# A change to a kernel

A Trainium2 kernel in raw Bass. Each change is traced through the code before it is run; then its result is given, and at the end why.

## The inputs

From the reference program:

~~~python
D_MODEL = 1024
BATCH = 1
SEQ = 256
DEPTH = 2
GRID_W = 64
CTX_LEN = 256
D_MIX = 1024
HEAD_DIM = 64
EPS = 1e-6
A_GROUPS = 4
A_WIDTH = A_GROUPS * HEAD_DIM
CHUNK = 128
B_HEADS = 8
B_KV_HEADS = 2
B_GROUP = B_HEADS // B_KV_HEADS
B_WIDTH = B_HEADS * HEAD_DIM
B_KV_WIDTH = B_KV_HEADS * HEAD_DIM
Q_BLOCK = 128
ATTN_SCALE = HEAD_DIM ** -0.5
ROPE_THETA = 10000.0
HALF_ROT = HEAD_DIM // 2
ROPE_FREQS = HALF_ROT // 2
C_HEADS = 4
C_WIDTH = C_HEADS * HEAD_DIM
M_CHUNK = 128
F_BIAS_LO = 3.0
F_BIAS_HI = 6.0
SPLIT_SIZES = (A_WIDTH, A_WIDTH, A_WIDTH,
               B_WIDTH, B_KV_WIDTH, B_KV_WIDTH, B_WIDTH,
               C_WIDTH, C_WIDTH, C_WIDTH, C_WIDTH, C_WIDTH, 4 * C_HEADS)
D_IN = 3 * A_WIDTH + 2 * B_WIDTH + 2 * B_KV_WIDTH + 5 * C_WIDTH + 4 * C_HEADS
N_MIXERS = 2
N_A_LAYERS = (DEPTH + 1) // 2
N_B_LAYERS = DEPTH // 2
ATTN_SCALE_2 = HEAD_DIM ** -0.5
A_DILATED = ((128, 1), (512, 4), (2048, 16))
A_N_GROUPS = 3
B_HEADS_2 = D_MODEL // HEAD_DIM
def setup_inputs(seed=0):
    out = dict(first_inputs(seed))
    for name, value in second_inputs(seed + 1).items():
        if name != "x":
            out[name + "_2"] = value
    return out
def setup_inputs(seed=0):
    import zlib
    import numpy as np
    out = dict(_drawn_inputs(seed))
    spreads = {}
    factors = {'b_ada': 4.506,
     'g_norm': 5.502,
     'b_s': 8.0,
     'g_q': 8.0,
     'g_k': 8.0,
     'g_head': 8.0,
     'norm_mix_2': 8.0,
     'norm_ffn_2': 4.813,
     'rel_bias_2': 4.696,
     'a_q_norm_2': 8.0,
     'a_k_norm_2': 8.0,
     'b_f_bias_2': 8.0,
     'b_q_norm_2': 8.0,
     'b_k_norm_2': 8.0,
     'router_group_b_2': 7.751,
     'router_expert_b_2': 8.0}
    for name, (base, spread) in spreads.items():
        noise = np.random.default_rng([zlib.crc32(name.encode()), seed]).standard_normal(out[name].shape)
        drawn = base * np.exp(spread * noise) if base else spread * noise
        out[name] = __import__('jax').numpy.asarray(drawn.astype(out[name].dtype))
    for name, factor in factors.items():
        out[name] = (out[name] * factor).astype(out[name].dtype)
    return out
~~~

## The kernel

This version passes the check below. Parts that the changes do not touch are left out, as marked.

~~~python
from contextlib import ExitStack
import numpy as np
import concourse.bass as bass
from concourse import mybir
F32 = mybir.dt.float32
F32R = mybir.dt.float32r
ALU = mybir.AluOpType
ACT = mybir.ActivationFunctionType
AX = mybir.AxisListType
D = 1024
KB = D // 128
T = 4
# ... lines 13 to 19 left out
D_IN = 3344
AU, AV, AZ, BQ, BK, BV, BZ, CQ, CK, CV, CO, CZ, CG = 0, 256, 512, 768, 1280, 1408, 1536, 2048, 2304, 2560, 2816, 3072, 3328
RING = 6
SLOT = 2048
GELU = 0.7978845608028654
N_EXP = 16
CONV = 3
FF = 256
PLACES = ((0,), (0, 1), (1,), (1,))
EXPERTS = [(s, e) for e in range(4) for s in (1, 0, 2, 3)]
MOE_UNITS = [(x, t) for x, (s, _) in enumerate(EXPERTS) for t in PLACES[s]]
MOE_ITEMS = [(0, 0), (0, 1)] + [it for x in range(1, N_EXP) for it in ((x, 0), (x, 1), (x - 1, 2))] + [(N_EXP - 1, 2)]
R_HOT, R_G16, R_LOGITS = 72, 192, 256
CHUNKS = [(3072, 3344), (1024, 1536), (512, 1024), (0, 512), (2048, 2560), (2560, 3072), (1536, 2048)]
CTX_LAST = [(3328, 3344), (1280, 1536), None, None, (2304, 2560), (2560, 2816), None]
VC, VCC, VC2, VG, VNM, VNF, VBS = 0, 8, 16, 24, 40, 56, 72
NVA = 80
K_ID, K_J, K_U, K_L, K_MU, K_ML, K_ONE, K_COS, K_SIN, K_W4, K_EPS, K_D1, K_D2, K_D3, K_H, K_SIDES, K_SUM = \
    0, 128, 256, 384, 512, 640, 768, 896, 1024, 1152, 1156, 1157, 1165, 1168, 1192, 1208, 1210
NK = 1230
# ... lines 40 to 46 stand in the diff
def max_steps(group):
    t0, blocks, _ = group
    return [(t, a) for t in range(2) for a in range(2)] if blocks == 4 else [(None, a) for a in range(2)]
def ring_items():
    items = []
    def chunk(kind, layer, lo, hi):
        for half in range(2):
            items.append((kind, layer, lo, hi, half))
# ... lines 55 to 57 left out
    for n in range(len(CHUNKS)):
        if n + 1 < len(CHUNKS):
            items.append(("win", 0, *CHUNKS[n + 1], 0))
        for kind, layer, c in MODS_BEHIND[0].get(n, ()):
            chunk(kind, layer, c * 512, c * 512 + 512)
        if n + 1 < len(CHUNKS):
            items.append(("win", 0, *CHUNKS[n + 1], 1))
    for c in MODS_DURING[0]:
# ... lines 66 to 75 stand in the diff
        chunk("wout", 1, n * 512, n * 512 + 512)
    for half in range(2):
# ... lines 78 to 94 left out
def build(nc, A, out):
    es = ExitStack()
    with es:
        def sb(name, cols, rows=128):
# ... lines 99 to 104 left out
        XT = sb("XT", KB * 512).rearrange("p (k n) -> p k n", k=KB)
        p_at = nc.sbuf_base
# ... lines 107 to 116 left out
        def split(name, cols, at):
            return nc.alloc_sbuf_tensor_at(name, [128, cols], F32R, offset=at)[:, :]
# ... lines 119 to 127 left out
        K = sb("K", NK)
        VA, VB, VD = sb("VA", NVA), sb("VB", 48), sb("VD", 96)
        vrows = Qf[:, 4000:4384]
        silu_c = sb("silu_c", 40)
        M1 = sb("M1", 96).rearrange("p (l s j) -> p l s j", l=2, s=2)
        M2 = sb("M2", 96).rearrange("p (l j) -> p l j", l=2)
        A1 = sb("A1", 32).rearrange("p (l s j) -> p l s j", l=2, s=2)
# ... lines 135 to 157 left out
        WH = split("WH", 4 * 512, gr_at).rearrange("p (c n) -> p c n", c=4)
        WL = split("WL", RING * SLOT, ring_at).rearrange("p (c n) -> p c n", c=RING)
        XH = split("XH", KB * 512, q_at).rearrange("p (k n) -> p k n", k=KB)
        XL = split("XL", KB * 512, xt_at).rearrange("p (k n) -> p k n", k=KB)
        YP = split("YP", 2 * KB * 256, xt_at).rearrange("p (s k n) -> p s k n", s=2, k=KB)
        ps = es.enter_context(nc.psum_tensor("ps", [128, 4096], F32))[:, :]
        hankel = nc.dram_tensor("hankel", [2, 3, 48, HANKEL], F32).ap()
        def bank(b, lo=0, hi=512):
            return ps[:, b * 512 + lo:b * 512 + hi]
# ... lines 167 to 184 left out
        gtmp = sm(64)
# ... lines 186 to 192 left out
        def S(name):
            if name not in sem:
                sem[name] = es.enter_context(nc.semaphore(name))
            return sem[name]
# ... lines 197 to 199 left out
        items = ring_items()
        for name in ("const_in", "rows_in", "rows_late", "x_in", "oh_in", "chain_dve", "chain_act", "pe_freed", "dve_freed",
                     "vec_T", "vec_cols", "silu_e", "silu_done", "ada_sums", "ada_cols", "mods_done",
                     "sq_sum", "xs", "xs_T", "xt_act", "xt_dve", "proj", "evict", "a2d", "d2a", "p2d", "d2p",
                     "p2a", "a2p", "row_scores", "row_max", "row_sum", "row_log", "max_rows", "max_T", "shift_rows", "scores", "probs",
# ... lines 205 to 211 stand in the diff
        class Count:
            def __init__(self):
                self.n = {}
            def up(self, name, k=1):
                self.n[name] = self.n.get(name, 0) + k
                return self.n[name]
# ... lines 218 to 220 left out
        for it in items:
            flat += [it + item for item in MOE_ITEMS] if it[0] == "moe" else [it]
        index = {}
        for n, it in enumerate(flat):
            index[it] = n
        def slot(n):
            return ring[:, (n % RING) * SLOT:(n % RING + 1) * SLOT]
        def item_ready(eng, n):
            eng.wait_ge(full[n % RING], 16 * fills[n])
        fills, per_slot = [], [0] * RING
        for n, it in enumerate(flat):
            per_slot[n % RING] += 2 if it[0] == "moe" and it[3] < 2 else 1
            fills.append(per_slot[n % RING])
        def dma_item(sp, n):
            it = flat[n]
            s = full[n % RING]
            if it[0] == "bwf":
                src = A["b_w_in_2"][0, :, 3072:3088].rearrange("(k p) n -> p k n", p=128)
# ... lines 239 to 254 stand in the diff
            if kind == "ada2":
                dve_items += 1
                released.append(("dve_freed", dve_items))
                continue
# ... lines 259 to 268 stand in the diff
                    units_at[n] = units
# ... lines 270 to 279 left out
                tiles = T if kind == "wout" and it[1] == 0 else 2
                released.append(("outp", outs + tiles - 1 if it[2] == 0 else outs))
                continue
            else:
                released.append(("w_lo", 48 * it[1] + MOE_ITEMS.index(it[2:4]) + 1))
                continue
            released.append(("proj", units))
# ... lines 287 to 295 stand in the diff
            return acc[:, a % 2, a // 2 % 2, :]
        def ada_cols_at(a):
            return bank(7 - a % 2 if a < 4 else 7, 8 * a, 8 * a + 8)
# ... lines 299 to 311 left out
        def _(sp):
            def free(n):
                for s_, value in used(n):
                    sp.wait_ge(s_, value)
# ... lines 316 to 340 left out
            sp.dma_start(K, A["consts"]).then_inc(S("const_in"), 16)
            while n < len(flat):
# ... lines 343 to 352 left out
                _, layer, x, part = flat[n]
                s, e = EXPERTS[x]
                free(n - RING)
                if (x, part) == (0, 0):
                    sp.wait_ge(S("groups"), layer + 1)
# ... lines 358 to 399 left out
        def block_weights(kind, l, chunks, k, n):
            lo = chunks[n][1]
# ... lines 402 to 415 stand in the diff
        SHIFT1 = [split(f"SHIFT1_{n}", 512, p_at + 4 * (2 * n * D_IN + AV)) for n in range(2)]
# ... lines 417 to 436 left out
        def pool_block2(pool):
# ... lines 438 to 448 left out
            nc.gpsimd.tensor_copy(jrev, K[:, K_J:K_J + 128]).then_inc(S("rounded"), 1)
# ... lines 450 to 462 left out
            nc.gpsimd.tensor_copy(rounded[:, 128:384], K[:, K_MU:K_MU + 256]).then_inc(S("rounded"), 1)
            nc.gpsimd.tensor_copy(both, K[:, K_H:K_H + 16]).then_inc(S("rounded"), 1)
        def act_block2(act, c, link, norm, transposed_rows, evict, from_dve, rstd_small, exponentials, row_sums, row_logs, gate_rows_out, s_):
            def split_x(n, half):
                act.wait_ge(S("xt_act"), 4 * n + 2 * half - 2)
                act.wait_ge(S("xt_dve"), 4 * n + 2 * half - 2)
# ... lines 469 to 647 left out
                        ops = ada_ops("ada2", 1, mod[n // 3])
# ... lines 649 to 832 left out
                ops = (op for ch in chunks for op in ada_ops("ada2", 1, ch))
# ... lines 834 to 1226 left out
        def rows(ap, n):
            return ap.unsqueeze(1).to_broadcast([ap.shape[0], n] + list(ap.shape[1:]))
# ... lines 1229 to 1245 left out
        def _(pool):
            nc.gpsimd.memset(RELB[32:33, :], NEG).then_inc(S("chain_pool"), 1)
            pool.dma_start(RELB[0:32, :], A["rel_bias_2"]).then_inc(S("rel_in"), 16)
# ... lines 1249 to 1253 left out
                           Qf[0:48, 0:6 * HANKEL].rearrange("c (g j) -> c g j", g=6)).then_inc(S("hk_out"), 16)
            pool.wait_ge(S("hk_out"), 16)
# ... lines 1256 to 1266 stand in the diff
            high(0)
            for q in range(56):
# ... lines 1269 to 1275 stand in the diff
                for half, w in enumerate((CQ, CV)):
                    pool.wait_ge(S("bz_tanh"), 2 * l + half + 1)
                    e, x = P[:, tiles, w:w + 256], P[:, tiles, BZ + 256 * half:BZ + 256 * half + 256]
                    nc.gpsimd.tensor_scalar(e, e, 0.5, 0.5, ALU.mult, ALU.add).then_inc(S("chain_pool"), 1)
                    chained += 1
                    pool.wait_ge(S("chain_pool"), chained)
                    nc.gpsimd.tensor_tensor(x, x, e, ALU.mult).then_inc(S("bz_silu"), 1)
# ... lines 1283 to 1290 left out
        def _(act):
# ... lines 1292 to 1315 left out
            act.dma_start(Pf[0:33, 5000:5000 + 3 * HANKEL], A["bucket_onehot"]).then_inc(S("oh_in"), 16)
# ... lines 1317 to 1321 left out
            s_.activation(silu_c[:, 0:24], VA[:, 0:24], ACT.Tanh, scale=0.5).then_inc(S("silu_e"), 1)
            def roots_ready():
                link(s_.activation(warm, eps, ACT.Sqrt))
            def first_rows():
                for t in range(T):
                    act.wait_ge(S(f"x_in_{t}"), 16)
                    link(s_.activation(XS[:, t, :], X[:, t, :], ACT.Square, accum_out=ss[:, t:t + 1]))
                s_.activation(rstd, ss, ACT.Sqrt, scale=1.0 / D, bias=eps).then_inc(S("a2d"), 1)
                from_dve()
                for t in range(T):
                    s_.activation(XS[:, t, :], X[:, t, :], ACT.Identity, scale=rstd[:, t:t + 1]
                                  ).then_inc(S("xs"), 1)
            def normalized_rows(tiles):
                roots_ready()
                for t in tiles:
                    act.wait_ge(S("x_tile"), c.up("x_tile"))
                    link(s_.activation(XS[:, t, :], X[:, t, :], ACT.Square, accum_out=ss[:, t:t + 1]))
                    s_.activation(rstd[:, t:t + 1], ss[:, t:t + 1], ACT.Sqrt, scale=1.0 / D, bias=eps
                                  ).then_inc(S("a2d"), 1)
                    from_dve()
                    s_.activation(XS[:, t, :], X[:, t, :], ACT.Identity, scale=rstd[:, t:t + 1]
                                  ).then_inc(S("xs"), 1)
            def twice_normalized_rows():
                roots_ready()
                for t in LAT:
# ... lines 1347 to 1357 left out
                    s_.activation(XS[:, t, :], y, ACT.Identity, scale=rstd[:, t:t + 1]).then_inc(S("xs"), 1)
            def norm(tiles, scale, shift, mods=0, dst=None):
                normalized_rows(tiles)
                if mods:
                    act.wait_ge(S("mods_done"), mods)
                transposed_rows(tiles, scale, shift, dst)
# ... lines 1364 to 1366 left out
            def transposed_block(k, tiles, scale, shift, dst=None):
                act.wait_ge(S("xs_T"), c.up("xs_T", 2) - 1)
                for s in ((0, 1) if len(tiles) == 4 else (0,)):
                    lo, hi = (256, 512) if s == 0 else (0, 256)
# ... lines 1371 to 1382 stand in the diff
                high(0)
                high(1)
                for k in (2, 4, 6):
                    if k + 2 < KB:
                        transposed_block(k + 2, range(T), scale, shift)
                    high(k)
                    high(k + 1)
            def evict(dst, src):
                u = c.up("evict") - 1
                act.wait_ge(S("proj"), u + 1)
                s_.activation(dst, src(bank(u % 4)), ACT.Copy).then_inc(S("evict"), 1)
            def from_dve():
                act.wait_ge(S("d2a"), c.up("d2a"))
            def tanh(dst, src, scale=0.5):
                s_.activation(dst, src, ACT.Tanh, scale=scale).then_inc(S("a2d"), 1)
            def rstd_small(dst, src, n):
                from_dve()
                s_.activation(dst, src, ACT.Sqrt, scale=1.0 / n, bias=eps).then_inc(S("a2d"), 1)
# ... lines 1401 to 1442 left out
            def attention_block1(l, logs):
                steps = row_steps(l)
                units = sum(blocks for _, blocks, _ in GROUPS[l])
# ... lines 1446 to 1457 left out
                for u in range(units):
# ... lines 1459 to 1464 left out
                    for q, h in logs[each * u:each * u + each]:
                        z = ZM[:, q, 128 * h:128 * h + 128]
                        s_.activation(z, z, ACT.Exp, bias=NMT[:, 4 * q + h:4 * q + h + 1]).then_inc(S("zm_exp"), 1)
            def block1(l):
# ... lines 1469 to 1483 stand in the diff
                    evict(QT[:, a, L[0] * 128:512], lambda b: b[:, L[0] * 128:512])
# ... lines 1485 to 1489 left out
                act.wait_ge(S("evict"), c.at("evict"))
                for half, w in enumerate((CQ, CV)):
                    s_.activation(P[:, L[0]:T, w:w + 256], P[:, L[0]:T, BZ + 256 * half:BZ + 256 * half + 256],
                                  ACT.Tanh, scale=0.5).then_inc(S("bz_tanh"), 1)
                attention_block1(l, [(q, h) for q in range(8) if q % 4 >= 2 or l == 0 for h in range(4)])
                for n in range(len(mlstm_units(l))):
# ... lines 1496 to 1498 left out
                    s_.activation(E[:, n % 2, 0:512], bank(4 + n % 2), ACT.Copy).then_inc(S("z_T_sb"), 1)
                if l == 1:
                    act.dma_start(GF, b128(A["g_final"])).then_inc(S("gf_in"), 16)
# ... lines 1502 to 1515 left out
        def _(dve):
# ... lines 1517 to 1521 left out
            def to(name, ins):
                ins.then_inc(S(name), 1)
                dve.wait_ge(S(name), c.up(name))
            def tt(out_, a, b, op):
                return v.tensor_tensor(out_, a, b, op)
# ... lines 1527 to 1546 left out
            def ada_ops(kind, l, ch):
                b_ = c.up("ada_dve") % 2
                sides = ((0, 0), (1, 8)) if kind == "ada" else ((0, 16),)
# ... lines 1550 to 1566 left out
            def ada(kind, l, ch):
                for _ in ada_ops(kind, l, ch):
                    pass
                ada_cols()
                a = c.up("ada") - 1
                pending.append((kind, l, ch, a, bank(6 + a % 2, 0, 8)))
            def ada_cols():
                if pending:
                    kind, l, ch, a, b = pending.pop()
                    dve.wait_ge(S("ada_cols"), a + 1)
                    src = b.rearrange("p (s j) -> p s j", s=2)
                    if kind == "ada":
                        link(tt(M1[:, l, :, 4 * ch:4 * ch + 4], src,
                                rows(VB[:, l * 24 + 4 * ch:l * 24 + 4 * ch + 4], 2), ALU.add))
# ... lines 1581 to 1595 stand in the diff
                if kind == "ada":
                    for s in range(2):
                        ins = v.scalar_tensor_tensor(A1[:, l, s, :], M1[:, l, s, 8:16], 1.0,
                                                     VA[:, VG + 8 * l:VG + 8 * l + 8], ALU.add, ALU.mult)
                        if s == 0:
                            link(ins)
                else:
                    for s, (at, col) in enumerate(((VNM, 8), (VNF, 32))):
                        ins = v.scalar_tensor_tensor(A2[:, l, s, :], M2[:, l, col:col + 8], 1.0,
                                                     VA[:, at + 8 * l:at + 8 * l + 8], ALU.add, ALU.mult)
                        if s == 0:
                            link(ins)
                to("mods_done", ins)
# ... lines 1609 to 1612 left out
            def norm(tiles, scale, shift, dst=None):
                for k in range(1, KB, 2):
                    transposed_block(k, tiles, scale, shift, dst)
            def transposed_block(k, tiles, scale, shift, dst=None):
                dve.wait_ge(S("xs_T"), c.up("xs_T", 2))
                for s in ((0, 1) if len(tiles) == 4 else (0,)):
                    lo, hi = (256, 512) if s == 0 else (0, 256)
# ... lines 1620 to 1628 stand in the diff
                low(0)
                low(1)
                for k in (2, 4, 6):
                    if k + 2 < KB:
                        transposed_block(k + 3, range(T), scale, shift)
                    low(k)
                    low(k + 1)
# ... lines 1636 to 1756 left out
                ops = (op for ch in chunks for op in ada_ops("ada2", 0, ch))
# ... lines 1758 to 1826 left out
            def twice_inverted(t):
# ... lines 1828 to 1836 left out
                link(v.reciprocal(rstd[:, t - 2:t - 1], rstd[:, t - 2:t - 1]))
# ... lines 1838 to 1860 stand in the diff
                    if l == 0 and k == 0:
                        dve.wait_ge(S("rows_in"), 16 * ROWS_EARLY)
                        link(ts(GQK[:, :, 0:64], GQK[:, :, 0:64], 0.125))
# ... lines 1864 to 1869 stand in the diff
                link(v.tensor_copy(BB, bank(7, 0, 64)))
                to("d2p", tt(Z, LI, BB[:, 0:32], ALU.subtract))
                from_pe()
                to("d2p", v.tensor_copy(Ef[:, 0:512], bank(4)))
# ... lines 1874 to 1913 left out
                dve.wait_ge(S("zm_exp"), 32 + 16 * l)
                dve.wait_ge(S("bz_silu"), 2 * l + 2)
# ... lines 1916 to 1961 left out
            def mlstm(l):
                units = mlstm_units(l)
# ... lines 1964 to 1995 left out
                for n in range(len(units) + 2):
# ... lines 1997 to 2000 left out
                    if n >= 2:
# ... lines 2002 to 2008 stand in the diff
                link(v.tensor_copy(hi.bitcast(F32R), bank(g, 0, HANKEL)[0:48, :]))
                ins = tt(lo.bitcast(F32R), bank(g, 0, HANKEL)[0:48, :], hi, ALU.subtract)
                if g < 2:
                    link(ins)
# ... lines 2013 to 2021 stand in the diff
            dve_block2(dve, c, invert_rstd, link, to, tt, ts, from_act, from_pe, ada_ops, ada_cols, pending, mods, norm, row_max, split_max, columns_of, out_proj, v)
        @block.tensor
        def _(pe):
# ... lines 2025 to 2035 left out
            def ada(sides, to=None):
                a, n = c.up("ada") - 1, c.up("ada_dve")
                pe.wait_ge(S("dve_freed"), 2 * n)
                to = bank(6 + a % 2, 0, 8) if to is None else to
                for s in range(sides):
                    for j in range(4):
# ... lines 2042 to 2051 stand in the diff
                        ins = mm(ada_rows_at(a)[32 * k:32 * k + 32, :], silu_c[:, 4 * half + k:4 * half + k + 32], w[:, k, :],
                                 start=(half == 0), stop=(half == 1))
                    ins.then_inc(S("ada_used"), 1)
            def ada_row_cols(chunks):
# ... lines 2056 to 2067 stand in the diff
                    for t in tiles:
                        if k == 0:
                            pe.wait_ge(S("xs"), c.up("xs"))
                        ins = tp(bank(k, 128 * t, 128 * t + 128), XS[:, t, 128 * k:128 * k + 128])
                    ins.then_inc(S("xs_T"), 1)
                if k == KB - 1:
                    c.up("xt_act", 4)
                    c.up("xt_dve", 4)
                    pe.wait_ge(S("xt_act"), 2)
                    pe.wait_ge(S("xt_dve"), 2)
            def norm_by_tile(tiles):
# ... lines 2079 to 2092 left out
                pe.wait_ge(S("xt_act"), c.up("xt_act", 4))
                pe.wait_ge(S("xt_dve"), c.up("xt_dve", 4))
            def unit(fill):
                u = c.up("proj") - 1
                if u >= 4:
                    pe.wait_ge(S("evict"), u - 3)
                fill(bank(u % 4)).then_inc(S("proj"), 1)
            def project(b, t, its, lo, hi, width, kk=4, lhs=lambda kb, t: XT[:, kb, 128 * t:128 * t + 128], blocks=range(KB)):
                for half, n in enumerate(its):
                    item_ready(pe, n)
                    w = slot(n)[:, 0:kk * width].rearrange("p (k n) -> p k n", k=kk)
                    for k in range(kk):
                        if half * kk + k not in blocks:
                            continue
# ... lines 2107 to 2128 stand in the diff
                        ins.then_inc(S("win_used"), 1)
            def from_dve(n=1):
                pe.wait_ge(S("d2p"), c.up("d2p", n))
# ... lines 2132 to 2146 left out
            def attention_block1(l):
                groups, chunks = GROUPS[l], MODS_DURING[l]
                units = [(g, kb) for g, (_, blocks, _) in enumerate(groups) for kb in range(blocks)]
                steps = row_steps(l)
                def step(n):
                    g, t, a = steps[n]
                    t0, blocks, kv = groups[g]
# ... lines 2154 to 2160 left out
                def transposed_scores(u):
                    g, kb = units[u]
                    t0, _, kv = groups[g]
# ... lines 2164 to 2170 left out
                def values(u):
                    g, kb = units[u]
                    _, blocks, kv = groups[g]
# ... lines 2174 to 2228 left out
            def mlstm(l):
                units, done = mlstm_units(l), 8 * l
# ... lines 2231 to 2234 left out
                def queries_by_keys(n):
                    cols, _, _, _, _ = tile_and_rows(n)
# ... lines 2237 to 2243 left out
                def transposed(n):
                    cols, _, q, d, j = tile_and_rows(n)
# ... lines 2246 to 2258 left out
                def numerators(n):
                    _, t, _, _, _ = tile_and_rows(n)
# ... lines 2261 to 2282 left out
            def block1(l):
                L = list(range(T)) if l == 0 else list(LAT)
                n = len(L)
                pe.wait_ge(S("mods_done"), l + 1)
                if l == 0:
                    norm(range(T), range(6, KB))
# ... lines 2289 to 2310 stand in the diff
                mm(bank(7, 32, 64), ones, LF, start=True, stop=True).then_inc(S("p2d"), 1)
# ... lines 2312 to 2340 left out
                pe.wait_ge(S("evict"), c.at("proj"))
# ... lines 2342 to 2344 left out
                pe.wait_ge(S("bz_silu"), 2 * l + 2)
# ... lines 2346 to 2352 left out
                def y_blocks(kbs):
                    from_dve()
                    for kb in kbs:
                        unit(lambda b: [tp(b[:, 128 * t:128 * t + 128], P[:, t, YB[kb]:YB[kb] + 128]) for t in L][-1])
                y_blocks((0, 1))
# ... lines 2358 to 2378 stand in the diff
            pe_block2(pe, c, mm, tp, ada, norm_by_tile, unit, project, from_dve, head, max_rows_transposed, row_bank, gate_rows, out_proj, gate_sets)
# ... lines 2380 to 2392 left out
        for half, at in ((0, s // 64), (1, s % 64)):
# ... lines 2394 to 2426 left out
def kernel(**inputs):
# ... lines 2428 to 2432 left out
    A = {n: nc.dram_tensor("in_" + n, a.shape, F32, kind="ExternalInput").ap() for n, a in arrays.items()}
# ... lines 2434 to 2437 left out
~~~

## The check

Each version is built for the chip and then run in the instruction-level simulator with its race detector on. The run must end, and the outputs must be finite and agree with the reference within bounds. A version can fail by a data race, a semaphore race, a deadlock, NaN or inf, wrong values, a read of memory that it has not written, or a refusal by the build. The simulator fills memory that was never written with NaN and refuses most reads of bytes that still belong to an earlier tile.

## Change 1, to the kernel above

~~~diff
--- before.py
+++ after.py
@@ -40,7 +40,7 @@
 HANKEL = 384
 DILATION = ((128, 1), (512, 4), (2048, 16))
 MODS_BEHIND = ({0: (('ada', 0, 4), ('ada', 0, 5)), 1: (('ada', 1, 0),), 2: (('ada', 1, 1), ('ada', 1, 2)), 3: (('ada', 1, 3),), 4: (('ada', 1, 4), ('ada', 1, 5))},
-               {0: (('ada2', 0, 3),), 1: (('ada2', 0, 4),), 2: (('ada2', 0, 5),), 3: (('ada2', 0, 6),), 4: (('ada2', 0, 7),), 5: (('ada2', 0, 8),), 6: (('ada2', 0, 9),)})
+               {0: (('ada3', 0, 3),), 1: (('ada3', 0, 4), ('ada3', 0, 5)), 2: (('ada3', 0, 6),), 3: (('ada3', 0, 7), ('ada3', 0, 8)), 4: (('ada3', 0, 9),)})
 MODS_DURING = ((0, 1, 2), (10, 11))
 GROUPS = ([(2, 4, 0), (2, 4, 1), (0, 2, 0), (0, 2, 1)], [(2, 4, 0), (2, 4, 1)])
 UNITS_BLOCK1 = 20
@@ -66,10 +66,14 @@
         chunk("ada2", 0, c * 512, c * 512 + 512)
     for n in range(2):
         chunk("wout", 0, n * 512, n * 512 + 512)
-    for n, (lo, hi) in enumerate(CHUNKS):
-        chunk("win", 1, lo, hi)
+    chunk("win", 1, *CHUNKS[0])
+    for n in range(len(CHUNKS)):
+        if n + 1 < len(CHUNKS):
+            items.append(("win", 1, *CHUNKS[n + 1], 0))
         for kind, layer, c in MODS_BEHIND[1].get(n, ()):
             chunk(kind, layer, c * 512, c * 512 + 512)
+        if n + 1 < len(CHUNKS):
+            items.append(("win", 1, *CHUNKS[n + 1], 1))
     for c in MODS_DURING[1]:
         chunk("ada2", 0, c * 512, c * 512 + 512)
     for n in range(2):
@@ -205,7 +209,7 @@
                      "pv", "o_used", "ones_in", "rounded", "gate_rows", "gate_rows_sb", "yT", "yT_act", "yT_dve", "outp", "hk_ps", "hk_sb", "hk_out", "hk_in",
                      "moe_gu", "moe_exp", "moe_hid", "moe_T", "moe_hT", "w_hi", "w_lo", "w_used", "h_lo", "x_hi", "x_lo",
                      "out_done", "chain_pool", "gf_in", "rel_in", "moe_dve", "vec_in", "ada_used", "ada_rows_sb", "ada_sums_done", "ada_cols0", "x_in_0", "x_in_1", "x_in_2", "x_in_3",
-                     "bz_tanh", "bz_silu", "zm_exp", "b_hi", "b_lo", "b_used", "y_hi", "y_lo", "gains", "xt_hi", "xt_lo", "win_lo", "win_used",
+                     "bz_tanh", "bz_silu", "zm_exp", "b_hi", "b_lo", "b_used", "y_hi", "y_lo", "gains", "xt_hi", "xt_lo", "win_hi", "win_lo", "win_lo1", "win_used",
                      "groups", "perm_T", "perm_T_sb", "px", "px_act", "px_dve", "lf_abs", "lf_ln", "lf", "cums", "cums_sb", "x_tile", "gained", "moe_y", "yg", "y_rows", "logits_T", "logits_sb",
                      "args_exp", "vw", "kv", "states", "qk", "z", "z_T", "z_T_sb", "from_state", "inter", "num", "num_used"):
             S(name)
@@ -239,16 +243,16 @@
                 dst = slot(n)[:, 0:KB * 16].rearrange("p (k n) -> p k n", k=KB)
             else:
                 kind, layer, lo, hi, half = it
-                w = A[{"ada": "w_ada", "ada2": "w_ada_2", "win": "w_in", "wout": "w_out", "awin": "a_w_in_2",
+                w = A[{"ada": "w_ada", "ada2": "w_ada_2", "ada3": "w_ada_2", "win": "w_in", "wout": "w_out", "awin": "a_w_in_2",
                        "awout": "a_w_out_2", "bwin": "b_w_in_2", "bwout": "b_w_out_2"}[kind]]
                 src = w[layer, half * 512:half * 512 + 512, lo:hi].rearrange("(k p) n -> p k n", p=128)
                 dst = slot(n)[:, 0:4 * (hi - lo)].rearrange("p (k n) -> p k n", k=4)
             sp.dma_start(dst, src).then_inc(s, 16)
         released, units, outs, dve_items, ada_items, mixed = [], 0, 0, 0, 0, 0
-        units_at = {}
+        units_at, chunk_units = {}, {}
         for n, it in enumerate(flat):
             kind = it[0]
-            if kind == "ada":
+            if kind in ("ada", "ada3"):
                 ada_items += 1
                 released.append(("ada_used", ada_items))
                 continue
@@ -259,10 +263,11 @@
             first = len(it) < 5 or it[4] == 0
             if kind == "win":
                 if first:
-                    units += T if it[1] == 0 or CTX_LAST[CHUNKS.index(it[2:4])] else 2
-                    if it[1] == 0:
-                        released.append(("win_used", 7 * CHUNKS.index(it[2:4]) + 4))
-                        continue
+                    ch = CHUNKS.index(it[2:4])
+                    units += T if it[1] == 0 or CTX_LAST[ch] else 2
+                    chunk_units[it[1], ch] = units
+                    released.append(("win_used", 49 * it[1] + 7 * ch + 4))
+                    continue
             elif kind in ("awin", "bwin"):
                 if first:
                     units += 2
@@ -287,9 +292,9 @@
         def used(n):
             r = released[n]
             return [(S(name), value) for name, value in (r if isinstance(r, list) else [r])]
-        ADA_ORDER = [(0, ch) for ch in range(4)] + [it[1:] for n in range(7) for it in MODS_BEHIND[0].get(n, ())]
-        def ada_index(l, ch):
-            return ADA_ORDER.index((l, ch))
+        ADA_ORDER = [("ada", 0, ch) for ch in range(4)] + [it for l in range(2) for n in range(7) for it in MODS_BEHIND[l].get(n, ())]
+        def ada_index(kind, l, ch):
+            return ADA_ORDER.index((kind, l, ch))
         def ada_rows_at(a):
             return bank(3 + a % 3) if a < 4 else bank(4 + a % 3)
         def ada_copy_at(a):
@@ -402,14 +407,19 @@
             it = index[(kind, l, lo, lo + 512, k // 4)]
             return slot(it)[:, 512 * (k % 4):512 * (k % 4) + 512], it
         rounded = split("rounded", 400, p_at + 4 * 12672)
-        def win_block(q):
+        PR = split("PR", 2 * D_IN, p_at)
+        HIGH2 = [WH[:, n] for n in range(4)] + [PR[:, D_IN * t + at:D_IN * t + at + 512] for t in range(2) for at in (AU, AZ, BZ, CO)]
+        HIGHS = ([WH[:, n] for n in range(4)], HIGH2)
+        def win_block(l, q):
             lo, hi = CHUNKS[q // 8]
             w, k = hi - lo, q % 8
-            it = index[("win", 0, lo, hi, k // 4)]
+            it = index[("win", l, lo, hi, k // 4)]
             cols = slice((k % 4) * w, (k % 4) * w + w)
-            return it, slot(it)[:, cols], WH[:, q % 4, 0:w], WL[:, it % RING, cols]
-        def win_block_used(q):
-            return ("win_used", 7 * (q // 8) + q % 8 + 1) if q % 8 < 7 else ("proj", T * (q // 8 + 1))
+            return it, slot(it)[:, cols], HIGHS[l][q % len(HIGHS[l])][:, 0:w], WL[:, it % RING, cols]
+        def win_block_used(l, q):
+            return ("win_used", 49 * l + 7 * (q // 8) + q % 8 + 1) if q % 8 < 7 else ("proj", chunk_units[l, q // 8])
+        def half_chunk(k, half):
+            return range(8 * k + 4 * half, 8 * k + 4 * half + 4) if k < len(CHUNKS) else ()
         jrev = rounded[:, 0:128]
         ident_r, causal, both = rounded[:, 0:128], [rounded[:, 128:256], rounded[:, 256:384]], rounded[:, 384:400]
         PB = [Ef[:, 0:1024], PTf[:, 0:1024]]
@@ -1256,11 +1266,11 @@
             chained = 1
             def high(q):
                 nonlocal chained
-                it, w, hi, _ = win_block(q)
+                it, w, hi, _ = win_block(0, q)
                 if q % 4 == 0:
                     item_ready(pool, it)
                 if q >= 4:
-                    name, value = win_block_used(q - 4)
+                    name, value = win_block_used(0, q - 4)
                     pool.wait_ge(S(name), value)
                 nc.gpsimd.tensor_copy(hi, w).then_inc(S("chain_pool"), 1)
                 chained += 1
@@ -1269,7 +1279,7 @@
                 if q < 55:
                     high(q + 1)
                 pool.wait_ge(S("chain_pool"), chained - (q < 55))
-                _, w, hi, lo = win_block(q)
+                _, w, hi, lo = win_block(0, q)
                 nc.gpsimd.tensor_tensor(lo, w, hi.bitcast(F32), ALU.subtract).then_inc(S("win_lo"), 1)
             for l in range(2):
                 tiles = slice(0, T) if l == 0 else slice(2, T)
@@ -1371,12 +1381,15 @@
                     ins = s_.activation(XT[:, k, lo:hi] if dst is None else dst[:, k, :], bank(k, lo, hi), ACT.Identity,
                                         scale=scale(s)[:, k:k + 1], bias=shift(s)[:, k:k + 1])
                 ins.then_inc(S("xt_act"), 1)
-            def first_layer_rows(scale, shift):
+            def split_rows(l, scale, shift):
                 def high(k):
-                    act.wait_ge(S("xt_act" if k % 2 == 0 else "xt_dve"), k // 2 + 1)
+                    act.wait_ge(S("xt_act" if k % 2 == 0 else "xt_dve"), 4 * l + k // 2 + 1)
                     s_.activation(XH[:, k], XT[:, k], ACT.Copy).then_inc(S("xt_hi"), 1)
-                first_rows()
-                act.wait_ge(S("mods_done"), 1)
+                if l == 0:
+                    first_rows()
+                else:
+                    normalized_rows(range(T))
+                act.wait_ge(S("mods_done"), l + 1)
                 transposed_block(0, range(T), scale, shift)
                 transposed_block(2, range(T), scale, shift)
                 act.wait_ge(S("hk_out"), 16)
@@ -1469,15 +1482,24 @@
                 L = list(range(T)) if l == 0 else list(LAT)
                 if l == 0:
                     act.wait_ge(S("const_in"), 16)
-                if l == 0:
-                    first_layer_rows(lambda s: A1[:, 0, s, :], lambda s: M1[:, 0, s, 0:8])
-                else:
-                    norm(range(T), lambda s: A1[:, l, s, :], lambda s: M1[:, l, s, 0:8], mods=l + 1)
+                split_rows(l, lambda s: A1[:, l, s, :], lambda s: M1[:, l, s, 0:8])
+                def highs(blocks):
+                    for q in blocks if l == 1 else ():
+                        it, w, hi_, _ = win_block(1, q)
+                        if q % 4 == 0:
+                            item_ready(act, it)
+                        if q >= len(HIGH2):
+                            name, value = win_block_used(1, q - len(HIGH2))
+                            act.wait_ge(S(name), value)
+                        s_.activation(hi_, w, ACT.Copy).then_inc(S("win_hi"), 1)
+                highs(range(12))
                 for k, (lo, hi) in enumerate(CHUNKS):
+                    highs(half_chunk(k + 1, 1))
                     for t in range(T):
                         rng = (lo, hi) if (t >= 2 or l == 0) else CTX_LAST[k]
                         if rng:
                             evict(P[:, t, rng[0]:rng[1]], lambda b, r=rng: b[:, 0:r[1] - r[0]])
+                    highs(half_chunk(k + 2, 0))
                     if k < 6:
                         post(l, k, L)
                 for a in range(4):
@@ -1581,15 +1603,19 @@
                     else:
                         link(tt(M2[:, l, 4 * ch:4 * ch + 4], src[:, 0, :],
                                 VD[:, l * 48 + 4 * ch:l * 48 + 4 * ch + 4], ALU.add))
-            def ada_copy(l, ch):
-                a = ada_index(l, ch)
+            def ada_copy(kind, l, ch):
+                a = ada_index(kind, l, ch)
                 dve.wait_ge(S("ada_used"), 2 * a + 2)
                 to("ada_rows_sb", v.tensor_copy(ada_copy_at(a), ada_rows_at(a)))
             def ada_sums(flushes, chunks):
                 dve.wait_ge(S("ada_cols0"), flushes)
-                for l, ch in chunks:
-                    ins = tt(M1[:, l, :, 4 * ch:4 * ch + 4], ada_cols_at(ada_index(l, ch)).rearrange("p (s j) -> p s j", s=2),
-                             rows(VB[:, l * 24 + 4 * ch:l * 24 + 4 * ch + 4], 2), ALU.add)
+                for kind, l, ch in chunks:
+                    b = ada_cols_at(ada_index(kind, l, ch))
+                    if kind == "ada":
+                        ins = tt(M1[:, l, :, 4 * ch:4 * ch + 4], b.rearrange("p (s j) -> p s j", s=2),
+                                 rows(VB[:, l * 24 + 4 * ch:l * 24 + 4 * ch + 4], 2), ALU.add)
+                    else:
+                        ins = tt(M2[:, l, 4 * ch:4 * ch + 4], b[:, 0:4], VD[:, l * 48 + 4 * ch:l * 48 + 4 * ch + 4], ALU.add)
                 to("ada_sums_done", ins)
             def mods(kind, l):
                 ada_cols()
@@ -1620,9 +1646,9 @@
                     ins = v.tensor_scalar(XT[:, k, lo:hi] if dst is None else dst[:, k, :], bank(k, lo, hi), scale(s)[:, k:k + 1],
                                           shift(s)[:, k:k + 1], ALU.mult, ALU.add)
                 ins.then_inc(S("xt_dve"), 1)
-            def first_layer_rows(scale, shift):
+            def split_rows(l, scale, shift):
                 def low(k):
-                    dve.wait_ge(S("xt_hi"), k + 1)
+                    dve.wait_ge(S("xt_hi"), 8 * l + k + 1)
                     tt(XL[:, k], XT[:, k], XH[:, k].bitcast(F32), ALU.subtract).then_inc(S("xt_lo"), 1)
                 transposed_block(1, range(T), scale, shift)
                 transposed_block(3, range(T), scale, shift)
@@ -1838,23 +1864,24 @@
                 link(ts(X[:, t, :], y, rstd[:, t - 2:t - 1]))
             def block1(l):
                 L = list(range(T)) if l == 0 else list(LAT)
-                if l == 0:
-                    first_layer_rows(lambda s: A1[:, 0, s, :], lambda s: M1[:, 0, s, 0:8])
-                else:
-                    norm(range(T), lambda s: A1[:, l, s, :], lambda s: M1[:, l, s, 0:8])
+                split_rows(l, lambda s: A1[:, l, s, :], lambda s: M1[:, l, s, 0:8])
+                def lows(blocks):
+                    for q in blocks if l == 1 else ():
+                        dve.wait_ge(S("win_hi"), q + 1)
+                        _, w, hi_, lo_ = win_block(1, q)
+                        tt(lo_, w, hi_.bitcast(F32), ALU.subtract).then_inc(S("win_lo1"), 1)
+                lows(range(12))
                 for k, (lo, hi) in enumerate(CHUNKS):
-                    for kind, layer, ch in MODS_BEHIND[l].get(k, ()) if l == 1 else ():
-                        ada(kind, layer, ch)
+                    lows(half_chunk(k + 1, 1))
                     units = 4 if (l == 0 or CTX_LAST[k]) else 2
                     if k == 6 and l == 1:
-                        ada_cols()
                         to("d2p", v.memset(gtmp[:, 0:1], 0.0))
-                    before = [[it[1:] for it in MODS_BEHIND[0].get(k - n, ())] if l == 0 else [] for n in (1, 2)]
+                    before = [MODS_BEHIND[l].get(k - n, ()) for n in (1, 2)]
                     for it in before[0]:
                         ada_copy(*it)
                     dve.wait_ge(S("evict"), c.up("evict", units))
                     if before[1]:
-                        ada_sums(3 + k, before[1])
+                        ada_sums(5 * l + 3 + k, before[1])
                     if k == 6 and l == 0:
                         mods("ada", 1)
                         to("d2p", v.memset(gtmp[:, 0:1], 0.0))
@@ -1864,6 +1891,7 @@
                     if l == 0 and k == 5:
                         dve.wait_ge(S("rows_late"), 16 * ROWS_LATE)
                         to("gains", ts(G2[:, 0:4:2], G2[:, 0:4:2], 0.125))
+                    lows(half_chunk(k + 2, 0))
                     if k < 6:
                         post(l, k, L)
                 from_pe()
@@ -2002,7 +2030,7 @@
                         normalized(n - 2)
                     if n == 6 and l == 0:
                         head_sums(l, (0, 1))
-            ada_copy(0, 0)
+            ada_copy("ada", 0, 0)
             for g in range(3):
                 dve.wait_ge(S("hk_ps"), g + 1)
                 hi, lo = (Qf[0:48, (3 * a + g) * HANKEL:(3 * a + g + 1) * HANKEL] for a in range(2))
@@ -2013,9 +2041,9 @@
             to("hk_sb", ins)
             invert_rstd(range(T))
             for ch in range(1, 4):
-                ada_copy(0, ch)
-                ada_sums(ch, [(0, ch - 1)])
-            ada_sums(4, [(0, 3)])
+                ada_copy("ada", 0, ch)
+                ada_sums(ch, [("ada", 0, ch - 1)])
+            ada_sums(4, [("ada", 0, 3)])
             mods("ada", 0)
             block1(0)
             block1(1)
@@ -2042,10 +2070,10 @@
                         ins = mm(to[:, 4 * s + j:4 * s + j + 1], acc[:, n % 2, s, 128 * j:128 * j + 128],
                                  ones[:, 0:1], start=True, stop=True)
                 ins.then_inc(S("ada_cols"), 1)
-            def ada_rows(l, ch):
-                a = ada_index(l, ch)
+            def ada_rows(kind, l, ch):
+                a = ada_index(kind, l, ch)
                 for half in range(2):
-                    n = index[("ada", l, 512 * ch, 512 * ch + 512, half)]
+                    n = index[(kind, l, 512 * ch, 512 * ch + 512, half)]
                     item_ready(pe, n)
                     w = slot(n).rearrange("p (k n) -> p k n", k=4)
                     for k in range(4):
@@ -2056,12 +2084,14 @@
                 flushes = c.up("flushes") - 1
                 if flushes > 4:
                     pe.wait_ge(S("ada_sums_done"), flushes)
-                for l, ch in chunks:
-                    a = ada_index(l, ch)
+                for kind, l, ch in chunks:
+                    a = ada_index(kind, l, ch)
                     pe.wait_ge(S("ada_rows_sb"), a + 1)
+                    to, sides = (slice(0, 5, 4), K[:, K_SIDES:K_SIDES + 2]) if kind == "ada" else \
+                        (slice(0, 1), K[:, K_SUM + 16:K_SUM + 17])
                     for j in range(4):
-                        ins = mm(ada_cols_at(a)[:, j:j + 5:4], ada_copy_at(a)[:, 128 * j:128 * j + 128],
-                                 K[:, K_SIDES:K_SIDES + 2], start=True, stop=True)
+                        ins = mm(ada_cols_at(a)[:, j + to.start:j + to.stop:to.step or 1], ada_copy_at(a)[:, 128 * j:128 * j + 128],
+                                 sides, start=True, stop=True)
                 ins.then_inc(S("ada_cols0"), 1)
             def norm(tiles, blocks=range(KB)):
                 for k in blocks:
@@ -2107,22 +2137,23 @@
                         ins = mm(b[:, 0:hi - lo], lhs(half * kk + k, t), w[:, k, lo:hi],
                                  start=(half == 0 and k == 0), stop=(half == len(its) - 1 and k == kk - 1))
                 return ins
-            def project_split(n):
-                w = CHUNKS[n][1] - CHUNKS[n][0]
-                us = [c.up("proj") - 1 for _ in range(T)]
+            def project_split(l, n):
+                lo, hi = CHUNKS[n]
+                parts = [(t, (lo, hi) if l == 0 or t >= 2 else CTX_LAST[n]) for t in range(T)]
+                parts = [(t, slice(r[0] - lo, r[1] - lo), c.up("proj") - 1) for t, r in parts if r]
                 for k in range(KB):
                     q = 8 * n + k
-                    _, _, hi, lo = win_block(q)
+                    _, _, high, low = win_block(l, q)
                     if n == 0:
-                        pe.wait_ge(S("xt_lo"), k + 1)
-                    pe.wait_ge(S("win_lo"), q + 1)
-                    for t in range(T):
-                        if k == 0 and us[t] >= 4:
-                            pe.wait_ge(S("evict"), us[t] - 3)
-                        b, cols = bank(us[t] % 4, 0, w), slice(128 * t, 128 * t + 128)
-                        mm(b, XH[:, k, cols], hi, start=(k == 0), stop=False)
-                        mm(b, XH[:, k, cols], lo, start=False, stop=False)
-                        ins = mm(b, XL[:, k, cols], hi, start=False, stop=(k == KB - 1))
+                        pe.wait_ge(S("xt_lo"), 8 * l + k + 1)
+                    pe.wait_ge(S("win_lo" if l == 0 else "win_lo1"), q + 1)
+                    for t, r, u in parts:
+                        if k == 0 and u >= 4:
+                            pe.wait_ge(S("evict"), u - 3)
+                        b, cols = bank(u % 4, 0, r.stop - r.start), slice(128 * t, 128 * t + 128)
+                        mm(b, XH[:, k, cols], high[:, r], start=(k == 0), stop=False)
+                        mm(b, XH[:, k, cols], low[:, r], start=False, stop=False)
+                        ins = mm(b, XL[:, k, cols], high[:, r], start=False, stop=(k == KB - 1))
                         if k == KB - 1:
                             ins.then_inc(S("proj"), 1)
                     if k < KB - 1:
@@ -2289,22 +2320,11 @@
                 else:
                     norm_by_tile(range(T))
                 for k, (lo, hi) in enumerate(CHUNKS):
-                    its = [index[("win", l, lo, hi, h)] for h in range(2)]
-                    if l == 0:
-                        project_split(k)
-                    for t in range(T) if l == 1 else ():
-                        r = (lo, hi) if (l == 0 or t >= 2) else CTX_LAST[k]
-                        if r:
-                            unit(lambda b: project(b, t, its, r[0] - lo, r[1] - lo, hi - lo))
-                    if l == 0:
-                        if k > 1:
-                            ada_row_cols([it[1:] for it in MODS_BEHIND[0][k - 2]])
-                        for it in MODS_BEHIND[0].get(k, ()):
-                            ada_rows(*it[1:])
-                    if l == 1 and k > 0:
-                        ada(1)
-                    if l == 1 and k == 6:
-                        ada(1)
+                    project_split(l, k)
+                    if k > 1 and k - 2 in MODS_BEHIND[l]:
+                        ada_row_cols(MODS_BEHIND[l][k - 2])
+                    for it in MODS_BEHIND[l].get(k, ()):
+                        ada_rows(*it)
                 from_dve()
                 for d in range(2):
                     mm(bank(7, 16 * d, 16 * d + 16), tri[d], LF[:, 16 * d:16 * d + 16], start=True, stop=True)
@@ -2358,21 +2378,21 @@
                 out_proj("wout", l, L, lambda kb, t: P[:, t, BQ + 128 * (kb - 2):BQ + 128 * (kb - 1)] if 2 <= kb < 6
                          else XT[:, kb, 128 * t:128 * t + 128], lambda: y_blocks((6, 7)))
             pe.wait_ge(S("silu_done"), 1)
-            ada_rows(0, 0)
-            ada_rows(0, 1)
+            ada_rows("ada", 0, 0)
+            ada_rows("ada", 0, 1)
             pe.wait_ge(S("oh_in"), 16)
             pe.wait_ge(S("rel_in"), 16)
             pe.wait_ge(S("chain_pool"), 1)
             for g in range(3):
                 mm(bank(g, 0, HANKEL)[0:48, :], RELB[0:33, :], Pf[0:33, 5000 + g * HANKEL:5000 + (g + 1) * HANKEL],
                    start=True, stop=True).then_inc(S("hk_ps"), 1)
-            ada_row_cols([(0, 0)])
+            ada_row_cols([("ada", 0, 0)])
             for ch in (2, 3):
-                ada_rows(0, ch)
-                ada_row_cols([(0, ch - 1)])
+                ada_rows("ada", 0, ch)
+                ada_row_cols([("ada", 0, ch - 1)])
             pe.wait_ge(S("hk_sb"), 1)
             norm(range(T), range(3))
-            ada_row_cols([(0, 3)])
+            ada_row_cols([("ada", 0, 3)])
             norm(range(T), range(3, 6))
             block1(0)
             block1(1)
~~~

### Trace

1. The diff, in order.
- `MODS_BEHIND[1]`: seven chunks of kind `ada3` behind win chunks 0 to 4.
- `ring_items`: layer 1 win halves interleaved with them.
- Semaphores: `win_hi` and `win_lo1` are new.
- Ring release: `ada3` uses `ada_used`; layer 1 first win halves use `win_used` from 49; `chunk_units` is new.
- `ADA_ORDER`: runs over both layers, so `ada_cols_at` reaches higher columns of bank 7.
- `PR`, `HIGH2` (12 high-part buffers, 8 in P tiles 0 and 1), `win_block(l, q)`, `half_chunk`.
- Pool: the layer argument only.
- ACT: `split_rows`, and `highs` for layer 1.
- DVE: `ada_copy` and `ada_sums` take a kind; `split_rows`; `lows`; `ada` and `ada_cols` leave the layer 1 chunk loop.
- PE: `ada_rows`, `ada_row_cols` with `K_SUM + 16`, `project_split(l, n)`; `ada(1)` is removed.

2. Indices. Layer 0 has a = 0..3 and then eight more, up to 11. Layer 1 has a = 12; 13, 14; 15; 16, 17; 18. `ada_cols_at(18)` is bank 7, columns 144 to 152, inside the bank. Row banks are `4 + a % 3`: 12→4, 13→5, 14→6, 15→4, 16→5, 17→6, 18→4. Does 15 overwrite 12 before its copy? At k=2 PE calls `ada_row_cols` for 12, which waits `ada_rows_sb` >= 13, and only then `ada_rows` for 15. The pairs 16, 17 and then 18 follow the same order.

3. Flush counts. Four early flushes and five in layer 0 make 9. Layer 1 flushes at k = 2..6, giving 10..14; DVE waits `5 * l + 3 + k` = 10..14. PE waits `ada_sums_done` >= 9 before flush ten and 13 before the last. Those agree, so one column flush cannot overtake the sums of the flush before.

4. Are the buffers in P free? `HIGH2` takes columns 0..1024, 1536..2048 and 2816..3328 of tiles 0 and 1. Layer 1 context evictions write 3328..3344, 1280..1536, 2304..2560 and 2560..2816. None overlaps. `SHIFT1_0` covers tile 0 columns 256..768, but its uses are left out. `rounded` starts at 12672, in tile 3.

5. Ring walk. Layer 1 items, numbered from its first: 0,1 chunk 0; 2 c1h0; 3,4 ada; 5 c1h1; 6 c2h0; 7..10 ada; 11 c2h1; 12 c3h0; 13,14 ada; 15 c3h1; 16 c4h0; 17..20 ada; 21 c4h1; 22 c5h0; 23,24 ada; 25 c5h1; 26,27 chunk 6.
ACT at k=1 wants q=20..23, item 11. That needs item 5 released by `proj` at the end of chunk 1. PE chunk 1 needs q=8..15 and the evictions of chunk 0, all issued earlier by ACT. No cycle.
At k=3, q=36..39 want item 21, which needs item 15: chunk 3 finished. Its units wait only for evictions up to chunk 1, and its lows came at k=2. No cycle.
At k=5, q=52..55 want item 27, which needs chunk 4, and `win_block_used(1, 40..43)`, the first four blocks of chunk 5. PE reaches them since DVE did q=40..47 by k=4. No cycle.

6. Reuse counts. `win_used` rises 7 per chunk, 49 per layer, so `49 * l + 7 * (q // 8) + q % 8 + 1` matches. q=12 waits for 50, chunk 0 block 0 of layer 1. Block 7 uses `proj` at `chunk_units`. In layer 0 that is 4, 8, ..., the old `T * (q // 8 + 1)`.

7. Splits of X. ACT calls blocks 0, 2, 4, 6; DVE 1, 3, 5, 7. Thresholds `4 * l + k // 2 + 1` and `8 * l + k + 1` continue the layer 0 totals of 4 and 8. The low part waits for `xt_hi`, and PE for `xt_lo`. For weights, `lows` waits for `win_hi` before writing the ring slot that ACT has read. The ACT and DVE outputs are F32R SBUF views, like those used for layer 0.

8. The new right operand `K[:, K_SUM + 16:K_SUM + 17]` is column 1226, below NK = 1230. Its contents are built in lines left out. The stationary slice `silu_c[:, 4*half+k : +32]` puts cond offset 16 at row 16 of each 32, so the column must select those rows; this stays open.

9. The end of chunk 6 in layer 1. DVE runs
`if k == 6 and l == 1:` / `to("d2p", v.memset(gtmp[:, 0:1], 0.0))`
and after that `dve.wait_ge(S("evict"), ...)` and, since `before[1]` is `MODS_BEHIND[1][4]`, `ada_sums(14, ...)`. That reads `b[:, 0:4]` of `ada_cols_at(18)`: bank 7, columns 144..148.
PE after `project_split(1, 6)` runs `ada_row_cols` (increment to 14), then `from_dve()`, then `mm(bank(7, 16 * d, 16 * d + 16), tri[d], ...)` and `mm(bank(7, 32, 64), ones, LF, ...)`.
Does `from_dve()` order those writes behind the DVE read? In layer 0 the memset follows `ada_sums` and `mods("ada", 1)`, so it does. In layer 1 it is issued before `ada_sums(14)`, so `d2p` can be met first. The old layer 1 code read its pending columns with `ada_cols()` before that memset; now nothing is pending and the read comes later.

10. Is there another edge? The `ada_sums_done` wait sits before flush 14 and asks for 13, not 14. No later `ada_row_cols` exists in this block. PE waits on nothing else before the bank 7 matmuls. DVE is moreover held back by the last `evict`, while PE is not. Hidden `post` lines could hold further `d2p` increments, but the printed layer 0 memset is plainly the paired signal.

11. Do disjoint columns save it? The Trainium skill's PSUM page says TensorE writing and VectorE reading one bank and quadrant at once is a collision even at disjoint columns, with wrong reads possible. All partitions take part: the matmuls write 128 rows and DVE reads 128. Bytes 0..64 and 144..148 differ, so only the bank rule is broken.

12. Earlier chunks: at k = 2..5 PE writes banks 0 to 6 between flushes, and bank 7 only after the previous sum. No earlier collision appears there.

13. Weighing. Ring order, counters and P reuse close. The constant column is a secondary risk of wrong values. The leading fault is the unordered bank 7 pair: `ada_sums(14)` on DVE against the gate-sum matmuls on PE. Whether the accesses meet depends on timing, but nothing orders them. The forecast is a PSUM bank conflict.

Verdict before the run: it fails with a data race (chance of passing: 32 in 100).

### Result

The version failed with a data race.

~~~text
PsumBankConflict: PSUM bank conflict (core 0): DVE READ(ps) and the earlier PE WRITE(ps) both use PSUM bank 7, partitions 0-31, and nothing orders them: the earlier instruction is PE instruction #1960 and engine DVE is only synchronized with PE instructions through #1957.
Prior Instruction I-9437 :  PE Matmult out=[dt.float32@ps_set+3616:[[4096, 128], [1, 32]]] in=[dt.float32@small_set+88:[[1000, 128], [1, 32]], dt.float32@K_set+768:[[1230, 128], [1, 128]]] start_tensor_calc=True stop_tensor_calc=True tile_size=(128, 128) tile_position=(0, 0)  update:S[p2d]++1
Current Instruction I-4727 : DVE TensorTensor wait:S[ada_cols0]>=14 out=[dt.float32@M2_set+36:[[96, 128], [1, 4]]] in=[dt.float32@ps_set+3728:[[4096, 128], [1, 4]], dt.float32@VD_set+36:[[96, 128], [1, 4]]] op=AluOpType.add  update:S[ada_sums_done]++1
~~~

## Trying a fix

Steps 9 to 11 found this fault. PE #1960 writes bank 7 columns 0-31 of the gate sums; DVE I-4727 reads columns 144-147 under `ada_cols0` >= 14. The early `d2p` memset releases PE first. It has to follow `ada_sums(14)`, as it already does in layer 0.

~~~diff
--- before.py
+++ after.py
@@ -1875,6 +1875,4 @@
                     lows(half_chunk(k + 1, 1))
                     units = 4 if (l == 0 or CTX_LAST[k]) else 2
-                    if k == 6 and l == 1:
-                        to("d2p", v.memset(gtmp[:, 0:1], 0.0))
                     before = [MODS_BEHIND[l].get(k - n, ()) for n in (1, 2)]
                     for it in before[0]:
@@ -1883,6 +1881,7 @@
                     if before[1]:
                         ada_sums(5 * l + 3 + k, before[1])
-                    if k == 6 and l == 0:
-                        mods("ada", 1)
+                    if k == 6:
+                        if l == 0:
+                            mods("ada", 1)
                         to("d2p", v.memset(gtmp[:, 0:1], 0.0))
                     if l == 0 and k == 0:
~~~

Each layer still raises `d2p` once here, so no count moves. The raise now follows the `ada_sums_done` wait inside `ada_sums`, which closes the bank 7 pair. PE issues flush 14 and all of chunk 6 before `from_dve()`, so the later raise makes no cycle. Open risks are what the first fault may hide: the contents of `K[:, K_SUM + 16]`, and the left-out uses of `SHIFT1` over the `HIGH2` columns. Passing is more likely than not. Chance of passing: 72 in 100.

The patched version passed the check.

The run confirms the repair in the simulator's check; the patched version was not run on a chip. The patch cures the fault. It gives up the chance for PE to begin the layer 1 gate sums before the last evictions, and keeps the whole change. The cause misplaces the PE write: "PE #1960 writes bank 7 columns 0-31" should say columns 32-63, since 3616 - 3584 = 32. The forecast's doubt about the `SHIFT1` uses rested on left-out lines.

## Why change 1 failed

The deciding rule comes from the skill's PSUM page, and the race detector applies it too: a TensorE write and a VectorE read need an order between them whenever they share a bank and quadrant, whatever their columns. On a chip they collide only if they overlap in time (not run). Before the change, `ada_cols()` read the pending columns ahead of the layer 1 memset, so `d2p` covered that read.

The trace in hindsight. Step 9 decided it, and steps 10 and 11 closed the other ways out. Two details are wrong, and neither changes the verdict. Step 11 calls 0..64 and 144..148 bytes, but they are fp32 columns of bank 7. Step 5 says that the lows of chunk 3 came at k=2, but `lows(half_chunk(k + 2, 0))` already issues q=24..27 at k=1, and only q=28..31 come at k=2.

Step 8 left the contents of the `K_SUM + 16` column open; its row 16 agrees with `VC2` = 16 and the 32-column slice of `silu_c`. Step 4 left the uses of `SHIFT1_0` unseen, and step 10 the hidden `post` lines. The patched version keeps all of those lines and passes, so none of these doubts is a fault that this check finds. That includes the `K_SUM + 16` column, the second risk that step 13 ranked.

To carry over. When a PSUM read moves to another place in its engine's order, check that the semaphore releasing the next TensorE write to that bank is still sent after the new read, and compare by bank and quadrant, not by column.
